# A change to a kernel

A Trainium2 kernel in raw Bass. Each change is traced through the code before it is run; then its result is given, and at the end why.

## The inputs

From the reference program:

~~~python
D_MODEL = 1024
BATCH = 1
SEQ = 256
DEPTH = 2
GRID_W = 64
CTX_LEN = 256
N_MIXERS = 3
D_FF = 4 * D_MODEL
DEEPNORM_ALPHA = (2 * DEPTH) ** 0.25
DEEPNORM_BETA = (8 * DEPTH) ** -0.25
LN_EPS = 1e-5
RMS_EPS = 1e-6
GLA_HEADS = 4
GLA_DK = D_MODEL // 2
GLA_DV = D_MODEL
GLA_HK = GLA_DK // GLA_HEADS
GLA_HV = GLA_DV // GLA_HEADS
GLA_RANK = 16
GLA_GATE_NORM = 16.0
GLA_CHUNK = 64
GLA_IN = 2 * GLA_DK + 2 * GLA_DV + 2 * GLA_RANK
SSD_DI = 2 * D_MODEL
SSD_HEADDIM = 64
SSD_HEADS = SSD_DI // SSD_HEADDIM
SSD_GROUPS = 8
SSD_REP = SSD_HEADS // SSD_GROUPS
SSD_STATE = 128
SSD_CONV = 5
SSD_CHUNK = 64
SSD_GN = SSD_GROUPS * SSD_STATE
SSD_CONV_DIM = SSD_DI + 2 * SSD_GN
SSD_IN = SSD_DI + SSD_CONV_DIM + 2 * SSD_HEADS
HY_ORDER = 2
HY_SHORT = 3
HY_EMB = 33
HY_FW = 64
HY_DECAY_TARGET = 1e-2
HY_FAST_DECAY = 0.3
HY_SLOW_DECAY = 1.5
HY_FILTER_GAIN = 0.05
HEAD_DIM = 64
ROPE_BASE = 10000.0
EPS = 1e-6
NEG_INF = -1e30
Q_BLOCK = 128
NA_HEADS = 8
NA_WIN_R = 8
NA_WIN_C = 16
def setup_inputs(seed=0):
    out = dict(first_inputs(seed))
    for name, value in second_inputs(seed + 1).items():
        if name != "x":
            out[name + "_2"] = value
    return out
def setup_inputs(seed=0):
    import zlib
    import numpy as np
    out = dict(_drawn_inputs(seed))
    spreads = {}
    factors = {'gla_b_a2': 5.122,
     'gla_norm': 8.0,
     'ssd_conv_b': 8.0,
     'ssd_d': 8.0,
     'ssd_norm': 8.0,
     'na_rpb_2': 8.0,
     'na_q_g_2': 8.0,
     'na_k_g_2': 8.0,
     'mla_cq_g_2': 8.0,
     'mla_ckv_g_2': 6.794,
     'mla_q_g_2': 8.0,
     'mla_k_g_2': 8.0,
     'diff_q_g_2': 8.0,
     'diff_k_g_2': 8.0,
     'diff_lk1_2': 5.045,
     'diff_lq2_2': 8.0,
     'diff_lk2_2': 3.063,
     'diff_subln_g_2': 3.768}
    for name, (base, spread) in spreads.items():
        noise = np.random.default_rng([zlib.crc32(name.encode()), seed]).standard_normal(out[name].shape)
        drawn = base * np.exp(spread * noise) if base else spread * noise
        out[name] = __import__('jax').numpy.asarray(drawn.astype(out[name].dtype))
    for name, factor in factors.items():
        out[name] = (out[name] * factor).astype(out[name].dtype)
    return out
~~~

## The kernel

This version passes the check below. Parts that the changes do not touch are left out, as marked.

~~~python
import math
from contextlib import ExitStack, contextmanager, nullcontext
import concourse.bass as bass
from concourse import mybir
from concourse.alu_op_type import AluOpType as ALU
F32 = mybir.dt.float32
F32R = mybir.dt.float32r
U8 = mybir.dt.uint8
ACT = mybir.ActivationFunctionType
AX_X = mybir.AxisListType.X
P = 128
D = 1024
KD = D // P
NCTX = 256
NLAT = 256
T = NCTX + NLAT
TT = T // P
CTX, LAT, ALL = (0, NCTX), (NCTX, T), (0, T)
ROW = 64
NCH = T // ROW
DEPTH = 2
# ... lines 22 to 25 left out
GH, GDK, GDV = 4, 128, 256
# ... lines 27 to 35 left out
NAH, MLH, DFH = 8, 8, 4
MQK, MNOPE, MROPE = 96, 64, 32
QL, KVL = 384, 256
BANKS = (0, 1, 2, 3)
RAW = 4
RING = 4
SLOT = 1024
VK = SLOT // 512
VS = KD // VK
FIRST = 3
# ... lines 46 to 51 stand in the diff
SHARED = {"halves_ready": "unit_scaled", "rank_rounded": "hat_edges", "norm_summed": "tables_made", "roped": "hat_factors", "mixed_gated": "maps_combined", "mixed_squared": "rows_final", "power_added": "rows_ready", "vectors_added": "unit_made", "group_summed": "unit_scaled", "group_turned": "top_made", "group_flat": "top_ready",
          "group_copied": "prob_ready", "group_biased": "prob_scaled", "group_shifted": "prob_turned",
          "second_made": "layer_normed", "tile_weighed": "rows_turned", "weighed_added": "rows_final", "weights_squared": "maps_combined", "power_ready": "slabs_in_0_3", "power_rates": "slabs_in_0_4", "power_spread": "values_mixed", "pairs_ready": "slabs_in_0_0", "second_copied": "scaled", "slabs_in_1_0": "values_mixed",
# ... lines 55 to 58 left out
QUAD = 32
# ... lines 60 to 63 left out
class Build:
# ... lines 65 to 86 left out
        self.joint = None
    def sem(self, name):
        name = SHARED.get(name, name)
        if name not in self.sems:
            self.sems[name] = self.ctx.enter_context(self.nc.semaphore(name))
            self.total[name] = self.base[name] = 0
        return self.sems[name]
    def tick(self, name, by=1):
        sem = self.sem(name)
        self.total[SHARED.get(name, name)] += by * self.times
        return sem
    def nth(self, name, n):
        self.sem(name)
        return self.base[SHARED.get(name, name)] + n
# ... lines 101 to 110 left out
        self.joint = None
    def plan(self, phase, sources, ends, engine, low=None, banks=BANKS, narrow=()):
        first, t0 = len(self.slots), len(self.tiles)
        for n, (src, kt, w) in enumerate(sources):
            part = low if isinstance(low, str) or low is None else low[n]
# ... lines 116 to 131 left out
                self.release.append(("product_done", len(self.tiles)))
# ... lines 133 to 146 left out
        _, kt, w, _ = self.slots[n]
        return self.wslots[:, n % RAW, 0:kt * w].rearrange("p (k w) -> p k w", k=kt)
    def part(self, buffer, n):
        _, kt, w, _ = self.slots[n]
# ... lines 151 to 156 left out
    def low(self, n):
        return self.paired(self.whi_r, n)[:, :, 1, :] if self.slots[n][2] == QUAD else self.part(self.wlo_r, n)
    def stream(self, sp, phase, ahead=False):
        first, count, _, _ = self.phases[phase]
# ... lines 161 to 175 left out
    def weights_split(self, n):
        return self.sem(f"weights_split_{self.slots[n][3]}"), self.split_nth[n]
# ... lines 178 to 188 left out
    def split_weights(self, engine, name, upto):
        upto = min(upto, len(self.slots) - 1)
        for n in range(self.next_split[name], upto + 1):
            if self.slots[n][3] == name:
                engine.wait_ge(self.sem("weights_rounded"), self.round_nth[n])
                engine.tensor_tensor(self.low(n), self.slot(n), self.high(self.whi, n), ALU.subtract)\
                    .then_inc(self.tick(f"weights_split_{name}"), 1)
        self.next_split[name] = max(self.next_split[name], upto + 1)
    def last_slot(self, g):
        return self.tiles[g][0]
    def passes(self, n, cols, parts):
        hi, lo = self.part(self.whi_r, n), self.part(self.wlo_r, n)
        out = []
        for k in range(self.slots[n][1]):
            xh, xl = parts(k)
            out += [(hi[:, k, cols], xh), (hi[:, k, cols], xl), (lo[:, k, cols], xh)]
        return out
# ... lines 206 to 212 left out
    def input(self, cols):
        return lambda k: (self.UH_r[:, k, cols[0]:cols[1]], self.UL_r[:, k, cols[0]:cols[1]])
    def evacuated(self, g):
        _, engine, nth = self.tiles[g]
        return self.sem(f"evacuated_{engine}"), nth + 1
    def reads_out(self, g):
        return self.tick(f"evacuated_{self.tiles[g][1]}")
    def bank(self, g):
        return self.psum[:, self.banks[g][0], :]
# ... lines 222 to 224 left out
    def product(self, pe, g, out_of, pairs, first=True, last=True, frees=True):
        if first:
            self.wait_bank(pe, g)
        for i, (l, r) in enumerate(pairs):
            ins = pe.matmul(out_of(self.bank(g)), l, r, start=first and i == 0, stop=last and i == len(pairs) - 1,
                            skip_group_check=not (first and last))
        if last:
            ins.then_inc(self.tick("product_done"), 1)
        elif frees:
            ins.then_inc(self.tick("weights_used"), 1)
    def first_products(self, pe, n, g, cols, beside=None):
# ... lines 236 to 241 left out
            pe.wait_ge(self.sem("input_split"), self.nth("input_split", k + 1))
# ... lines 243 to 253 left out
                pe.wait_ge(self.sem("input_split"), self.nth("input_split", k + 1))
# ... lines 255 to 265 left out
    def products(self, pe, phase, j, cols, parts):
        s0, _, t0, _ = self.phases[phase]
        pe.wait_ge(*self.weights_split(s0 + j))
        self.product(pe, t0 + j, lambda x: x[:, cols[0]:cols[1]], self.passes(s0 + j, slice(0, P), parts))
# ... lines 270 to 279 left out
        s0, _, t0, _ = self.phases[phase]
        n, g0 = s0 + s, t0 + s // VS * TT
# ... lines 282 to 286 left out
    def first_products_by_token(self, pe, phase, beside):
        s0, _, t0, _ = self.phases[phase]
# ... lines 289 to 294 left out
            pe.wait_ge(self.sem("input_split"), self.nth("input_split", 1))
# ... lines 296 to 301 left out
        for s in range(VS):
# ... lines 303 to 307 left out
            for i in range(VK):
# ... lines 309 to 311 left out
                pe.wait_ge(self.sem("input_split"), self.nth("input_split", k + 1))
                for j in range(TT):
                    xh, xl = self.tokens(k, j)
                    self.product(pe, t0 + j, lambda x: x, [(xh, hi[:, i, :]), (xl, hi[:, i, :]), (xh, lo[:, i, :])],
                                 first=k == 0, last=k == KD - 1, frees=i == VK - 1 and j == TT - 1)
# ... lines 317 to 330 left out
        b.psum = ctx.enter_context(nc.psum_tensor("psum", [P, 8, 512], F32))
        b.wslots = b.sb(ctx, "wslots", [P, RAW, SLOT])
        b.eps = b.sb(ctx, "eps", [P, 2])
# ... lines 334 to 338 left out
        b.H2 = b.sb(ctx, "h2", [P, KD, T])
        b.ident = b.sb(ctx, "ident", [P, P])
        b.snake = b.sb(ctx, "snake", [P, P])
        b.ones = b.sb(ctx, "ones", [P, P])
        b.half_ones = b.sb(ctx, "half_ones", [P, P])
        b.cols = b.sb(ctx, "cols", [P, 5, P])
        b.mod1 = b.sb(ctx, "mod1", [P, DEPTH, 48, 2])
        b.mod2 = b.sb(ctx, "mod2", [P, DEPTH, 24, 2])
        b.small = b.sb(ctx, "small", [P, 2 * AM])
# ... lines 348 to 373 left out
C_ADAB, C_DTB, C_ALOG = (2, 0), (2, 96), (2, 97)
# ... lines 375 to 379 left out
def make_plan(b):
# ... lines 381 to 389 left out
    def feature_major(phase, w, engine="act", low="pool", banks=BANKS, narrow=()):
        s = tiles(w, KD)
        b.plan(phase, s, [1] * len(s), engine, low, banks, narrow)
    def token_major(phase, w, low="pool"):
# ... lines 394 to 424 left out
    z0, g0 = 3744, 5280
    def mix(l, r):
        a, u = g0 + r * D, d["w_br_2"][l, r]
        gate = tiles(d["w_in_2"][l][:, a:a + D], KD)
        pairs = [x for i in range(KD // 2) for x in (gate[2 * i], gate[2 * i + 1],
                                                     (u[:, 2 * i * P:2 * (i + 1) * P], BW // P, 2 * P))]
        b.plan(f"mix{l}_{r}", pairs, [1, 1, 2] * (KD // 2), ["act", "act", "dve"] * (KD // 2), "dve",
               MIX_BANKS if r < 2 else BANKS, range(len(pairs)) if l == DEPTH - 1 else ())
# ... lines 433 to 439 stand in the diff
        s = [x for a, e in ((1536, 1920), (1920, 2176), (2208 - QUAD, 2208), (z0 + BW, z0 + 2 * BW)) for x in tiles(w[:, a:e], KD)]
        b.plan(f"latent{l}", s, [1] * len(s), ["dve"] * RANKS + ["act"] * (len(s) - RANKS), "pool", LATENT_BANKS,
               (0, 1, 2, *range(RANKS + 1, len(s))) if own else ())
# ... lines 443 to 453 left out
def ada_step(b, pe, phase, i, bank, own=False):
    s0, _, t0, _ = b.phases[phase]
    r, k = divmod(i, KD)
    blk = 1 if phase == "ada_scan" else 0
    if k == 0 and r and not own:
        pe.wait_ge(*b.evacuated(t0 + r - 1))
# ... lines 460 to 463 left out
        ins = pe.matmul(b.psum[32 * q:32 * q + 32, bank, :], b.ada_c[:, blk, k, :],
                        b.slot(n)[:, 0, q % 2 * 512:(q % 2 + 1) * 512], start=k == 0, stop=k == KD - 1,
                        skip_group_check=True)
        if q % 2 and not (k == KD - 1 and q == 3):
            ins.then_inc(b.tick("weights_used"), 1)
    if k == KD - 1:
        ins.then_inc(b.tick("product_done"), 1)
def ada_copy(b, act, phase, r, bank):
    g = b.phases[phase][2] + r
    act.wait_ge(b.sem("product_done"), g + 1)
    act.wait_ge(b.sem("vectors_turned"), ADA_ROUND[phase] + r)
    act.activation(b.ada_flat[:], b.psum[:, bank, :], ACT.Copy).then_inc(b.reads_out(g), 1)
def ada_turn(b, pe, phase, r, bank):
    pe.wait_ge(*b.evacuated(b.phases[phase][2] + r))
    for t in range(4):
        ins = pe.transpose(b.psum[:, bank, t * P:(t + 1) * P], b.ada_flat[:, t * P:(t + 1) * P], b.ident[:])
# ... lines 480 to 482 left out
def ada_finish(b, engine, r, src):
# ... lines 484 to 487 left out
    bias = b.cols[:, where[0], where[1] + m0:where[1] + m0 + AM].rearrange("p (q t) -> p q t", q=4)
# ... lines 489 to 501 left out
        elif not blk and vec in (2, 5):
            engine.tensor_scalar(v, v, 1.0 / ALPHA, None, ALU.mult).then_inc(b.tick("vectors_shifted"), 1)
class VectorSums:
# ... lines 505 to 507 left out
        self.SUM, self.TURNED = banks
# ... lines 509 to 524 left out
    def add(self, dve, m):
# ... lines 526 to 528 left out
        A = len(self.accs)
# ... lines 530 to 532 left out
        for v in range(2):
            acc, c = self.accs[g % A][:, 2 * v:2 * v + 2, :], b.ada_c[:, self.vectors[g][0], k, v:v + 1]
# ... lines 535 to 565 left out
        src = self.b.psum[:, self.TURNED, :].rearrange("p (t v h w) -> p h t v w", t=4, v=2, h=2)
# ... lines 567 to 586 left out
        bias = b.cols[:, where[0], at:at + KD].rearrange("p (h t) -> p h t", h=2).unsqueeze(3).broadcast_to([P, 2, KD // 2, 2])
# ... lines 588 to 596 left out
        elif not blk and vec in (2, 5):
            engine.tensor_scalar(v, v, 1.0 / ALPHA, None, ALU.mult)
def idle_work(b, pe, bank, n, w=4):
    for _ in range(n):
        pe.matmul(b.psum[:, bank, 0:w * P], b.ident[:], b.ones[:].unsqueeze(1).broadcast_to([P, w, P]), start=True, stop=True)
# ... lines 602 to 693 left out
            act.wait_ge(b.sem("product_done"), g + 1)
# ... lines 695 to 701 left out
        src = b.psum[:, self.TURNED[z], 0:2 * P].rearrange("p (t a c w) -> p a c t w", t=2, a=2, c=2)
        bias = b.cols[:, C_ADAB[0], C_ADAB[1]:C_ADAB[1] + 2 * KD]
# ... lines 704 to 785 left out
        scale = b.cols[:, C_ADAB[0], C_ADAB[1] + KD:C_ADAB[1] + 2 * KD]
# ... lines 787 to 797 left out
        engine.wait_ge(b.sem("input_split"), b.nth("input_split", k - 1))
# ... lines 799 to 804 left out
        ins = dve.tensor_scalar(b.raw[:, k % 2, a:e], b.H1[:, k, a:e], b.mod1[:, l, sc + k, v:v + 1],
                                b.mod1[:, l, sh + k, v:v + 1], ALU.mult, ALU.add)
# ... lines 807 to 815 left out
def residual(b, dve, l, gate, seg, g, m, rate=None, ahead=AHEAD):
    b.split_weights(dve, "dve", b.last_slot(g) + ahead)
    dve.wait_ge(b.sem("product_done"), g + 1)
    src = b.bank(g)
    if rate is not None:
        src, (a, e) = rate[1], seg
# ... lines 822 to 828 left out
        ins = dve.scalar_tensor_tensor(b.H1[:, m, a:e], src[:, a:e], b.mod1[:, l, gate * KD + m, v:v + 1],
                                       b.H1[:, m, a:e], ALU.mult, ALU.add)
    ins.then_inc(b.reads_out(g), 1)
class LayerSums:
    SHIFT, SUM, SQUARES = 4, 5, 6
    RING = 4
    def __init__(self, b, st, l, gate, seg, g0, late, rate=None, sq=None, acc=None):
        self.b, self.l, self.gate, self.seg, self.g0, self.late = b, l, gate, seg, g0, late
        self.n = seg[1] - seg[0]
        self.shift = b.sb(st, "ln_shift", [P, self.n])
        self.sq = b.sb(st, "ln_sq", [P, self.RING, self.n]) if sq is None else sq
        self.acc = b.sb(st, "ln_acc", [P, 2, self.n]) if acc is None else acc[:, :, 0:self.n]
        self.rate = None if rate is None else (rate[:], b.sb(st, "ln_scaled", [P, T]))
    def tile(self, m):
        return self.b.H1[:, m, self.seg[0]:self.seg[1]]
# ... lines 844 to 889 left out
        def add_square(m):
            if m >= 2:
                dve.wait_ge(b.sem("squares_summed"), b.nth("squares_summed", m - 1))
            dve.wait_ge(b.sem("tile_squared"), b.nth("tile_squared", m + 1))
            dve.tensor_tensor(self.acc[:, 1, :], self.sq[:, 0, :] if m == 1 else self.acc[:, 1, :], self.sq[:, m % self.RING, :],
                              ALU.add).then_inc(b.tick("squares_summed"), 1)
# ... lines 896 to 922 left out
        super().__init__(b, st, l, gate, seg, g0, late, sq=sq, acc=acc)
        self.w0 = (2 * l + 1) * KD
# ... lines 925 to 985 left out
        def add_square(m):
            if m >= 2:
                dve.wait_ge(b.sem("squares_summed"), b.nth("squares_summed", m - 1))
            dve.wait_ge(b.sem("tile_squared"), b.nth("tile_squared", m + 1))
            dve.tensor_tensor(self.acc[:, 1, :], self.sq[:, 0, :] if m == 1 else self.acc[:, 1, :], self.sq[:, m % self.RING, :],
                              ALU.add).then_inc(b.tick("squares_summed"), 1)
# ... lines 992 to 1019 left out
    act.activation(x, x, ACT.Identity, bias=column(b, C_LNB, w), scale=column(b, C_LNG, w)).then_inc(b.tick("layer_normed"), 1)
def layer_norm_stage(b, l, i, seg, follow, room=None, bring=None):
    a, e = seg
    n = e - a
    nt = n // P
    MEAN, SUM, SQUARES, RATE = 4, 5, 6, 7
    parts = [(v, x) for v, x in enumerate((LAT, CTX)) if seg == ALL or v == 0]
    w0 = (2 * l + i) * KD
    st = ExitStack()
    with st:
        stat = b.sb(st, "ln_stat", [P, 3, TT])
# ... lines 1031 to 1034 left out
        def tile(k):
            return b.H1[:, k, a:e]
        with b.stage() as block:
            @block.sync
            def _(sp):
                if bring:
                    bring(sp)
                b.load(sp, follow[2] + RING + RAW - 1)
            @block.tensor
            def _(pe):
                def spread(bank, row):
                    for t in range(nt):
                        ins = pe.transpose(b.psum[:, bank, t * P:(t + 1) * P], stat[:, row, t:t + 1].broadcast_to([P, P]), b.ident[:])
                    return ins
                pe.wait_ge(b.sem("mean_ready"), b.nth("mean_ready", 1))
                spread(MEAN, 0).then_inc(b.tick("mean_spread"), 1)
                pe.wait_ge(b.sem("rates_ready"), b.nth("rates_ready", 1))
# ... lines 1052 to 1061 left out
                    act.wait_ge(b.sem("scaled"), b.nth("scaled", k + 1))
# ... lines 1063 to 1074 left out
                    dve.tensor_tensor(tile(k), tile(k), b.psum[:, RATE, 0:n], ALU.mult).then_inc(b.tick("scaled"), 1)
# ... lines 1076 to 1084 left out
                dve.wait_ge(b.sem("deviation_ready"), b.nth("deviation_ready", 1))
# ... lines 1086 to 1088 left out
                dve.wait_ge(b.sem("rate_spread"), b.nth("rate_spread", 1))
# ... lines 1090 to 1109 left out
def layer_input_norm(b):
    a, e = LAT
    nt = NLAT // P
    MEAN, SUM, SQUARES, RATE, POWER = 4, 5, 6, 7, 5
    n0, _, g0, _ = b.phases["na_qk0"]
    w0 = 3 * KD
# ... lines 1116 to 1118 left out
        stat = b.sb(st, "in_stat", [P, 9, 2])
# ... lines 1120 to 1124 left out
        def tile(k):
            return b.H1[:, k, a:e]
        with b.stage() as block:
            @block.sync
            def _(sp):
                b.load(sp, n0 + RING + RAW - 1)
            @block.tensor
            def _(pe):
                def spread(bank, src):
                    for t in range(nt):
                        ins = pe.transpose(b.psum[:, bank, a + t * P:a + (t + 1) * P], src[:, t:t + 1].broadcast_to([P, P]),
                                           b.ident[:])
                    return ins
# ... lines 1138 to 1140 left out
                pe.wait_ge(b.sem("rates_ready"), b.nth("rates_ready", 1))
# ... lines 1142 to 1153 left out
                    act.wait_ge(b.sem("scaled"), b.nth("scaled", k + 1))
# ... lines 1155 to 1180 left out
                    dve.tensor_tensor(tile(k), tile(k), b.psum[:, RATE, a:e], ALU.mult).then_inc(b.tick("scaled"), 1)
# ... lines 1182 to 1184 left out
                        dve.wait_ge(b.sem("input_split"), b.nth("input_split", k - 1))
# ... lines 1186 to 1205 left out
                dve.wait_ge(b.sem("deviation_ready"), b.nth("deviation_ready", 1))
                dve.reciprocal(var, var).then_inc(b.tick("rates_ready"), 1)
                dve.wait_ge(b.sem("rates_ready"), b.nth("rates_ready", 1))
# ... lines 1209 to 1214 left out
                dve.wait_ge(b.sem("deviation_ready"), b.nth("deviation_ready", 2))
                dve.reciprocal(power, power).then_inc(b.tick("power_rates"), 1)
                dve.wait_ge(b.sem("rate_spread"), b.nth("rate_spread", 1))
# ... lines 1218 to 1254 left out
        u0, _, t0, _ = b.phases[f"ffn{l}_up0"]
# ... lines 1256 to 1395 left out
            def _(pool):
                if second:
                    for g in range(len(vectors.vectors)):
                        vectors.finish(pool, g, True)
                else:
                    sums.pool_weights(pool)
# ... lines 1402 to 1520 left out
            def _(pool):
                front.pool(pool)
                pool.memset(wa[:], 0.0).then_inc(b.tick("padded"), 1)
                pool.memset(reset[:], 1.0).then_inc(b.tick("reset_ready"), 1)
                pool.wait_ge(b.sem("reset_ready"), b.nth("reset_ready", 1))
                pool.memset(reset[:].rearrange("p (c r) -> p c r", r=P)[:, :, 0:1], 0.0).then_inc(b.tick("reset_ready"), 1)
# ... lines 1527 to 1677 left out
def gla_core(b, qk, v, cum, oT, stat):
    d = b.dram
    qT, kT = qk[:, :, 0, :], qk[:, :, 1, :]
    INV = 1.0 / GATE_NORM
# ... lines 1682 to 1742 left out
            def _(sp):
                sp.wait_ge(b.sem("vectors_added"), b.nth("vectors_added", 0))
                sp.wait_ge(b.sem("gate_summed"), b.nth("gate_summed", 0))
                sp.dma_start(wide_masks, d["c_gla_masks"].rearrange("p (z n k) -> p z n k", z=2, k=P))\
                    .then_inc(b.tick("masks_in", 16), 16)
                sp.dma_start(diag2[:], d["c_diag2"]).then_inc(b.tick("masks_in", 16), 16)
                b.stream(sp, "ada_core")
# ... lines 1750 to 1959 left out
            def _(pool):
                def finish_vectors(r):
                    pool.wait_ge(b.sem("vectors_copied"), b.nth("vectors_copied", r + 1))
                    ada_finish(b, pool, 1 + r, vec)
                for r in range(2):
                    finish_vectors(r)
# ... lines 1966 to 2065 left out
            def _(sp):
                b.stream(sp, "gla_out")
# ... lines 2068 to 2168 left out
def ssd_project(b, xs, bt, bT, cT, z, s, tok, dskip, rows, pick, unit, hide):
    d = b.dram
    R = 2 * SH
# ... lines 2172 to 2189 left out
            def _(sp):
                sp.dma_start(dskip[:], d["ssd_d"][0:1, :].broadcast_to([P, SH]))\
                    .then_inc(b.tick("scan_constants_in", 16), 16)
                for phase in ("ssd_dt", "ssd_z", "ssd_xbc"):
                    b.stream(sp, phase)
# ... lines 2195 to 2217 left out
            def _(pool):
                b.split_weights(pool, "pool", x0 + xn - 1)
# ... lines 2220 to 2345 left out
    def spread(ap):
        return ap.unsqueeze(2).broadcast_to([P, SH, SHD])
# ... lines 2348 to 2365 left out
            def _(sp):
                b.stream(sp, "ada_scan")
# ... lines 2368 to 2587 left out
def ssd_out(b, y, yh, yl, power):
# ... lines 2589 to 2591 left out
    with st:
# ... lines 2593 to 2598 left out
        with b.stage() as block:
            w0, _, wt, wn = b.phases["ssd_out"]
            SUM = 4
            @block.sync
            def _(sp):
                b.stream(sp, "ssd_out")
            @block.tensor
            def _(pe):
                def passes(s):
                    k0 = s % 2 * KD
                    return b.passes(w0 + s, slice(0, P), lambda k: (yh_r[:, k0 + k, :], yl_r[:, k0 + k, :]))
                def first_product(f):
# ... lines 2611 to 2614 left out
                    b.product(pe, wt, lambda x: x[:, NCTX:T], passes(s)[3 * k:3 * k + 3], first=f == 0, last=f == NF - 1,
                              frees=k == KD - 1)
# ... lines 2617 to 2630 left out
            def _(act):
# ... lines 2632 to 2643 left out
                act.activation(rate[:], b.psum[:, SUM, 0:NLAT], ACT.Sqrt, bias=b.eps[:, 1:2], scale=1.0 / SDI)\
                    .then_inc(b.tick("deviation_ready"), 1)
# ... lines 2646 to 2652 left out
                last = b.last_slot(wt + wn - 1)
# ... lines 2654 to 2658 left out
            def _(dve):
# ... lines 2660 to 2675 left out
                dve.wait_ge(b.sem("deviation_ready"), b.nth("deviation_ready", 1))
                dve.reciprocal(rate[:], rate[:]).then_inc(b.tick("rates_ready"), 1)
                dve.wait_ge(b.sem("rates_ready"), b.nth("rates_ready", 1))
                sums.vector(dve)
def attention_layer(b, l, out):
    last = l == DEPTH - 1
    seg = LAT if last else ALL
    st = ExitStack()
    with st:
        o = b.sb(st, "att_o", [P, 3, BW // P, T])
        with ExitStack() as heads:
# ... lines 2687 to 2693 stand in the diff
            with ExitStack() as latent:
                at = b.nc.sbuf_base
# ... lines 2696 to 2706 left out
                with ExitStack() as fill:
                    attend_pairs(b, l, 1, n, last, MixFill(b, fill, l, 0, seg, o))
            project_heads(b, l, "diff", seg, {**m, "z": o[:, 2]})
# ... lines 2710 to 2722 stand in the diff
        stat = b.sb(st, "in_stat", [P, TT])
        raw = b.sb(st, "in_raw", [P, 2, NLAT])
        with b.stage() as block:
            @block.sync
            def _(sp):
# ... lines 2728 to 2758 stand in the diff
                    (c, d), v, k = units[u]
# ... lines 2760 to 2779 stand in the diff
    if n >= 2:
        pe.wait_ge(b.sem("deviation_ready"), b.nth("deviation_ready", n - 1))
    w = cols[1] - cols[0]
    pe.matmul(b.psum[0:rows, 4 + n % 2, 0:w], ones, sq[0:rows, n % 2, 0:w], start=True, stop=True)\
        .then_inc(b.tick("square_added"), 1)
def square_for_norm(b, pool, n, g, x, sq, rows, cols):
    pool.wait_ge(*b.evacuated(g))
# ... lines 2787 to 2789 left out
    pool.tensor_tensor(sq[0:rows, n % 2, 0:w], x, x, ALU.mult).then_inc(b.tick("squared"), 1)
def deviation_for_norm(b, act, n, rstd, rows, cols, width):
# ... lines 2792 to 2795 left out
    act.activation(rstd[0:rows, n % 2, 0:w], b.psum[0:rows, 4 + n % 2, 0:w], ACT.Sqrt,
                         bias=b.eps[0:rows, 1:2], scale=1.0 / width).then_inc(b.tick("deviation_ready"), 1)
def scale_for_norm(b, dve, n, x, rstd, rows, cols, gain):
    w = cols[1] - cols[0]
    r = rstd[0:rows, n % 2, 0:w]
    dve.wait_ge(b.sem("deviation_ready"), b.nth("deviation_ready", n + 1))
    dve.reciprocal(r, r).then_inc(b.tick("dve_step"), 1)
# ... lines 2803 to 2819 left out
def project_heads(b, l, kind, seg, m):
    d = b.dram
    rope = kind == "diff"
    gains = (C_NAQ, C_NAK) if kind == "na" else (C_DFQ, C_DFK)
    st = ExitStack()
    with st:
        sq = b.sb(st, "head_sq", [P, 2, T])
        rstd = b.sb(st, "head_rstd", [P, 2, T])
        if rope:
            tab = b.sb(st, "rope_tab", [P, 2, NLAT])
            turn = b.sb(st, "rope_turn", [P, P])
# ... lines 2831 to 2836 stand in the diff
            return (m["q"] if n < 4 else m["k"])[:, n % 4, NCTX:T]
        with b.stage() as block:
            q0, _, qt, _ = b.phases[f"{kind}_qk{l}"]
            v0, _, vt, _ = b.phases[f"{kind}_v{l}"]
            z0, _, zt, _ = b.phases[f"{kind}_z{l}"]
            @block.sync
            def _(sp):
                if rope:
                    sp.wait_ge(b.sem("scores_ready"), b.nth("scores_ready", 0))
                    sp.dma_start(tab[:], d["c_rope_diff"]).then_inc(b.tick("rope_in", 16), 16)
                    sp.dma_start(turn[:], d["c_turn_diff"]).then_inc(b.tick("rope_in", 16), 16)
                for x in ("qk", "v", "z"):
                    b.stream(sp, f"{kind}_{x}{l}")
            @block.gpsimd
            def _(pool):
                for n in range(8):
                    b.split_weights(pool, "pool", q0 + n + AHEAD)
                    square_for_norm(b, pool, n, qt + n, tile(n), sq, P, cols[n])
                b.split_weights(pool, "pool", z0 + 3 + AHEAD)
# ... lines 2856 to 2873 stand in the diff
                        if j == 0:
                            pe.wait_ge(b.sem("rope_in"), b.nth("rope_in", 32))
                            pe.wait_ge(b.sem("lam_products"), b.nth("lam_products", 1))
                            pe.wait_ge(b.sem("deviation_ready"), b.nth("deviation_ready", 8))
# ... lines 2878 to 2882 left out
            def _(act):
# ... lines 2884 to 2892 stand in the diff
                for n in range(5, 8):
                    deviation_for_norm(b, act, n, rstd, P, cols[n], 64)
                b.round_weights(act, v0 + VS - 1 + AHEAD)
                for j in range(TT):
                    act.wait_ge(b.sem("product_done"), vt + j + 1)
                    act.activation(m["v"][:, j, :], b.bank(vt + j), ACT.Copy).then_inc(b.reads_out(vt + j), 1)
                if rope:
                    act.wait_ge(*b.evacuated(sum(b.phases[f"mix{l}_0"][2:]) - 1))
                for j in range(4):
                    b.round_weights(act, b.last_slot(zt + j) + AHEAD)
                    act.wait_ge(b.sem("product_done"), zt + j + 1)
                    act.activation(m["z"][:, j, seg[0]:seg[1]], b.bank(zt + j)[:, seg[0]:seg[1]], ACT.Silu)\
                        .then_inc(b.reads_out(zt + j), 1)
# ... lines 2906 to 2909 left out
            def _(dve):
                if rope:
# ... lines 2912 to 2917 stand in the diff
                    dve.wait_ge(b.sem("rope_in"), b.nth("rope_in", 32))
# ... lines 2919 to 2931 left out
def project_latent(b, l, seg, m, c):
# ... lines 2933 to 2939 left out
    units = [("q", j) for j in (latent if seg == LAT else latent + context)]
# ... lines 2941 to 2946 left out
    with st:
        room = b.H1[:].rearrange("p k t -> p (k t)")
        x = room[:, 0:3 * MLH * MQK].rearrange("p (i h c) -> p i h c", i=3, h=MLH)
        sq = room[:, 3 * MLH * MQK:5 * MLH * MQK].rearrange("p (i n) -> p i n", i=2)
# ... lines 2951 to 2955 left out
        pairs = b.sb(st, "mla_pairs", [2 * QUAD, MROPE])
# ... lines 2957 to 2969 left out
        def halves(y):
# ... lines 2971 to 2978 left out
            def _(sp):
                sp.wait_ge(b.sem("square_added"), b.nth("square_added", 0))
                sp.dma_start(tab[:], d["c_rope_mla"]).then_inc(b.tick("rope_in", 16), 16)
                sp.dma_start(turn[:], d["c_turn_mla"]).then_inc(b.tick("rope_in", 16), 16)
                for y in ("uq", "ukv"):
                    b.stream(sp, f"mla_{y}{l}")
# ... lines 2985 to 3214 left out
def attend_pairs(b, l, r, m, last, fill):
# ... lines 3216 to 3218 left out
    PAIRS = 4
# ... lines 3220 to 3632 left out
def attend_maps(b, l, m, last, fill):
# ... lines 3634 to 3653 left out
    with st:
# ... lines 3655 to 3661 left out
        with b.stage() as block:
            @block.sync
            def _(sp):
                b.load(sp, fill.end + RAW - 1)
# ... lines 3666 to 3729 left out
            def _(act):
                def exps(n):
                    for a in range(2):
# ... lines 3733 to 3735 left out
                        act.activation(prob[:, n % 2, a, 0:keys(n)], b.psum[:, SCORE[a], 0:keys(n)], ACT.Exp,
                                       bias=top[:, n % 2, a, 1:2], scale=scale, accum_out=den[:, n % 2, a:a + 1])\
# ... lines 3738 to 3759 left out
            def _(pool):
                fill.pool(pool, 0, fill.steps)
            @block.vector
            def _(dve):
# ... lines 3764 to 3792 left out
                def subnorm(gq):
                    dve.wait_ge(b.sem("deviation_ready"), b.nth("deviation_ready", gq + 1))
                    x = ss[:, gq, :]
                    dve.reciprocal(x, x).then_inc(b.tick("dve_step"), 1)
# ... lines 3797 to 3825 left out
def merge(b, l, seg, o, out):
# ... lines 3827 to 3829 left out
    with st:
# ... lines 3831 to 3833 left out
        oh = b.sb(st, "merge_o_hi", [P, BW // P, T])
        ol = b.sb(st, "merge_o_lo", [P, BW // P, T])
# ... lines 3836 to 3842 stand in the diff
            final = b.sb(st, "final", [P, KD, NLAT])
            tok = b.sb(st, "out_tokens", [P, 2, D])
            PIECES = ((0, 4), (4, KD - 1), (KD - 1, KD))
        with b.stage() as block:
            first = b.phases[f"mix{l}_2"][0]
            w0, _, wt, _ = b.phases[f"merge{l}"]
# ... lines 3849 to 3860 left out
            def _(pe):
# ... lines 3862 to 3864 left out
                def turn(j):
                    pe.wait_ge(*b.evacuated(wt + j))
                    if j >= 4:
                        pe.wait_ge(b.sem("tile_copied"), b.nth("tile_copied", j - 3))
# ... lines 3869 to 3891 stand in the diff
                act.wait_ge(b.sem("gated"), b.nth("gated", 0))
# ... lines 3893 to 3895 left out
                for j in range(KD):
                    if j < KD - 1:
                        act.wait_ge(b.sem("branch_added"), b.nth("branch_added", j + 1))
                    else:
                        act.wait_ge(b.sem("last_added"), b.nth("last_added", 1))
# ... lines 3901 to 3905 left out
                for j in range(KD):
                    b.round_weights(act, w0 + j + AHEAD)
                    if not norm:
# ... lines 3909 to 3918 stand in the diff
            @block.gpsimd
            def _(pool):
                for t in range(2 * KD - 1):
                    mix_pool(b, pool, l, 2, t, seg, y, tmp)
                if norm:
                    b.split_weights(pool, "pool", w0 + KD + FIRST - 1)
            @block.vector
            def _(dve):
                b.split_weights(dve, "dve", first + 1)
                split_branch(b, dve, o, oh, ol_r, 2, seg, 1)
                def split_sum(j):
                    dve.wait_ge(b.sem("input_rounded"), b.nth("input_rounded", j + 1))
                    dve.tensor_tensor(b.UL_r[:, j, a:e], y[:, j, a:e], b.UH[:, j, a:e], ALU.subtract)\
                        .then_inc(b.tick("input_split"), 1)
# ... lines 3933 to 3938 left out
                dve.wait_ge(*b.evacuated(b.phases[f"mix{l}_2"][2] + 2 * KD - 1))
                dve.tensor_tensor(y[:, j, a:e], y[:, j, a:e], tmp[:, j % 2, a:e], ALU.add).then_inc(b.tick("last_added"), 1)
                for j in range(KD - 3, KD):
                    split_sum(j)
                def add_square(j):
                    dve.wait_ge(b.sem("norm_squared"), b.nth("norm_squared", j + 1))
                    if j == 0:
                        ins = dve.tensor_copy(acc[:], sq[:, 0, :])
                    else:
                        dve.wait_ge(b.sem("norm_added"), b.nth("norm_added", j))
                        ins = dve.tensor_tensor(acc[:], acc[:], sq[:, j % 2, :], ALU.add)
# ... lines 3950 to 3960 stand in the diff
                                               for w in (final[:, j, :], x, y2))
                                if odd:
# ... lines 3963 to 3969 stand in the diff
    with st:
        tok = b.sb(st, "out_tokens", [P, 2, D])
# ... lines 3972 to 3998 left out
            def _(sp):
                sp.wait_ge(b.sem("output_ready"), b.nth("output_ready", 4))
                sp.dma_start(out[0].rearrange("(t p) n -> p t n", p=P), tok[:]).then_inc(b.tick("stored", 16), 16)
                for name, ap in (dump(b) if dump else {}).items():
                    sp.dma_start(b.dram[name], ap).then_inc(b.tick("stored", 16), 16)
                sp.wait_ge(b.sem("stored"), b.all("stored"))
# ... lines 4005 to 4072 left out
~~~

## The check

Each version is built for the chip and then run in the instruction-level simulator with its race detector on. The run must end, and the outputs must be finite and agree with the reference within bounds. A version can fail by a data race, a semaphore race, a deadlock, NaN or inf, wrong values, a read of memory that it has not written, or a refusal by the build. The simulator fills memory that was never written with NaN and refuses most reads of bytes that still belong to an earlier tile.

## Change 1, to the kernel above

~~~diff
--- before.py
+++ after.py
@@ -46,6 +46,7 @@
 CONTEXT_FIRST = 5
 AHEAD = 3
 MIX_BANKS = (1, 2, 3)
+NORM_BANKS = (5, 7)
 LATENT_BANKS = (1, 2)
 RANKS = (QL + KVL) // P
 AM = 2 * SLOT // P
@@ -433,7 +434,7 @@
     for l in range(DEPTH):
         w = d["w_in_2"][l]
         own = l == DEPTH - 1
-        feature_major(f"na_qk{l}", w[:, 0:1024], low="pool" if own else ["dve"] * RING + ["pool"] * (KD - RING),
+        feature_major(f"na_qk{l}", w[:, 0:1024], low=["dve" if n < RING and not own or FIRST <= n <= RING + 1 and own else "pool" for n in range(KD)],
                       narrow=range(4) if own else ())
         token_major(f"na_v{l}", w[:, 1024:1536])
         feature_major(f"na_z{l}", w[:, z0:z0 + BW], narrow=range(4) if own else ())
@@ -2687,7 +2688,7 @@
             qk = b.sb(heads, "att_qk", [P, 2 * BW // P, T])
             m = {"q": qk[:, 0:BW // P], "k": qk[:, BW // P:], "v": b.sb(heads, "att_v", [P, TT, BW])}
             if l:
-                input_norm(b, l)
+                input_norm(b, l, m["q"])
             else:
                 layer_input_norm(b)
             project_heads(b, l, "na", seg, {**m, "z": o[:, 0]})
@@ -2710,13 +2711,11 @@
             with ExitStack() as fill:
                 attend_maps(b, l, {**m, "z": o[:, 2], "rows": o[:, 0, 0], "squares": o[:, 0, 1]}, last, MixFill(b, fill, l, 1, seg, o))
         merge(b, l, seg, o, out)
-def input_norm(b, l):
+def input_norm(b, l, q):
     n0, _, g0, _ = b.phases[f"na_qk{l}"]
-    SUM, RATE = 5, 6
-    parts = [(LAT, 0)] if l == 0 else [(LAT, 0), (CTX, 1)]
-    a, e = LAT if l == 0 else ALL
-    nt = (e - a) // P
-    units = [(part, v, k) for part, v in parts for k in range(KD)]
+    RATE = (6, 5)
+    halves = [(LAT, 0, NORM_BANKS[0]), (CTX, 1, NORM_BANKS[1])]
+    units = [(cols, v, k) for cols, v, _ in halves for k in range(KD)]
     st = ExitStack()
     with st:
         b.sb(st, "heads_room", [P, 4, T])
@@ -2728,31 +2727,30 @@
                 b.load(sp, n0 + RING + RAW - 1)
             @block.tensor
             def _(pe):
-                def spread():
-                    pe.wait_ge(b.sem("rates_ready"), b.nth("rates_ready", 1))
-                    for t in range(nt):
-                        ins = pe.transpose(b.psum[:, RATE, a + t * P:a + (t + 1) * P], stat[:, t:t + 1].broadcast_to([P, P]),
-                                           b.ident[:])
+                for v, ((c, d), _, _) in enumerate(halves):
+                    pe.wait_ge(b.sem("rates_ready"), b.nth("rates_ready", v + 1))
+                    for t in range(c // P, d // P):
+                        ins = pe.transpose(b.psum[:, RATE[v], t * P:(t + 1) * P], stat[:, t:t + 1].broadcast_to([P, P]), b.ident[:])
                     ins.then_inc(b.tick("rate_spread"), 1)
-                if l == 0:
-                    b.part_products(pe, n0, g0, CTX, [CONTEXT_FIRST], True, False)
-                    spread()
-                    b.part_products(pe, n0, g0, CTX, range(CONTEXT_FIRST + 1, KD), True, False)
-                    b.part_products(pe, n0, g0, LAT, range(KD), False, True)
-                else:
-                    spread()
-                    b.first_products(pe, n0, g0, [LAT] * FIRST)
+                idle_work(b, pe, 4, 4, 2)
+                b.first_products(pe, n0, g0, [LAT] * FIRST)
             @block.scalar
             def _(act):
-                if l:
-                    act.wait_ge(b.sem("norm_summed"), b.nth("norm_summed", 0))
-                act.activation(stat[:, 0:nt], b.psum[:, SUM, 0:nt], ACT.Sqrt, bias=b.eps[:, 1:2], scale=1.0 / D)\
-                    .then_inc(b.tick("deviation_ready"), 1)
-                b.round_weights(act, n0 + RING - 1)
+                for v, ((c, d), _, bank) in enumerate(halves):
+                    act.wait_ge(b.sem("norm_summed"), b.nth("norm_summed", v - 1))
+                    x = slice(c // P, d // P)
+                    act.activation(stat[:, x], b.psum[:, bank, x], ACT.Sqrt, bias=b.eps[:, 1:2], scale=1.0 / D)\
+                        .then_inc(b.tick("deviation_ready"), 1)
                 for u, ((c, d), v, k) in enumerate(units):
                     act.wait_ge(b.sem("scaled"), b.nth("scaled", u + 1))
                     act.activation(b.UH_r[:, k, c:d], raw[:, u % 2, :], ACT.Identity, bias=b.mod2[:, l, k, v:v + 1])\
                         .then_inc(b.tick("input_rounded"), 1)
+                    if u == 1:
+                        b.round_weights(act, n0 + RING - 1)
+                    if u == KD + 2:
+                        act.wait_ge(b.sem("product_done"), g0 + 1)
+                        act.activation(q[:, 0, LAT[0]:LAT[1]], b.bank(g0)[:, LAT[0]:LAT[1]], ACT.Copy).then_inc(b.reads_out(g0), 1)
+                        b.round_weights(act, n0 + RING)
             @block.vector
             def _(dve):
                 def split(u):
@@ -2760,20 +2758,24 @@
                     dve.wait_ge(b.sem("input_rounded"), b.nth("input_rounded", u + 1))
                     dve.scalar_tensor_tensor(b.UL_r[:, k, c:d], raw[:, u % 2, :], b.mod2[:, l, k, v:v + 1], b.UH[:, k, c:d],
                                              ALU.add, ALU.subtract).then_inc(b.tick("input_split"), 1)
-                dve.wait_ge(b.sem("deviation_ready"), b.nth("deviation_ready", 1))
-                dve.reciprocal(stat[:, 0:nt], stat[:, 0:nt]).then_inc(b.tick("rates_ready"), 1)
-                dve.wait_ge(b.sem("rate_spread"), b.nth("rate_spread", 1))
+                for v, ((c, d), _, _) in enumerate(halves):
+                    x = stat[:, c // P:d // P]
+                    dve.wait_ge(b.sem("deviation_ready"), b.nth("deviation_ready", v + 1))
+                    dve.reciprocal(x, x).then_inc(b.tick("rates_ready"), 1)
                 for u, ((c, d), v, k) in enumerate(units):
+                    if k == 0:
+                        dve.wait_ge(b.sem("rate_spread"), b.nth("rate_spread", v + 1))
                     if u >= 2:
                         dve.wait_ge(b.sem("input_split"), b.nth("input_split", u - 1))
                     dve.scalar_tensor_tensor(raw[:, u % 2, :], b.H2[:, k, c:d], b.mod2[:, l, KD + k, v:v + 1],
-                                             b.psum[:, RATE, c:d], ALU.mult, ALU.mult).then_inc(b.tick("scaled"), 1)
+                                             b.psum[:, RATE[v], c:d], ALU.mult, ALU.mult).then_inc(b.tick("scaled"), 1)
+                    if u == KD:
+                        b.split_weights(dve, "dve", n0 + RING - 1)
+                    if u == KD + 4:
+                        b.split_weights(dve, "dve", n0 + RING)
                     if u:
                         split(u - 1)
                 split(len(units) - 1)
-            @block.gpsimd
-            def _(pool):
-                b.split_weights(pool, "pool", n0 + RING - 1)
 def sum_for_norm(b, pe, n, ones, sq, cols):
     rows = ones.shape[0]
     pe.wait_ge(b.sem("squared"), b.nth("squared", n + 1))
@@ -2831,6 +2833,8 @@
             tmp = b.sb(st, "rope_tmp", [P, 2, NLAT])
             prod = b.sb(st, "lam_prod", [64, 2])
         cols = [seg] * 4 + [ALL] * 4
+        joint = kind == "na" and l == DEPTH - 1
+        lag = 3 if joint else 2
         def tile(n):
             return (m["q"] if n < 4 else m["k"])[:, n % 4, cols[n][0]:cols[n][1]]
         def latents(n):
@@ -2856,18 +2860,24 @@
             @block.tensor
             def _(pe):
                 for n in range(8):
-                    if n == 4 and not rope:
+                    if n == 4 and not rope and not joint:
                         pe.wait_ge(b.sem("input_split"), b.nth("input_split", 0))
                     if rope and b.banks[qt + n][0] == 0:
                         pe.wait_ge(b.sem("gated"), b.nth("gated", 0))
-                    if rope or n >= FIRST:
+                    if joint and n == 4:
+                        pairs = b.passes(q0 + n, slice(0, P), b.input(ALL))
+                        pe.wait_ge(*b.weights_split(q0 + n))
+                        for k in range(KD):
+                            pe.wait_ge(b.sem("input_split"), b.nth("input_split", k + 1 - KD))
+                            b.product(pe, qt + n, lambda x: x, pairs[3 * k:3 * k + 3], first=k == 0, last=k == KD - 1, frees=False)
+                    elif rope or n >= FIRST:
                         b.products(pe, f"{kind}_qk{l}", n, cols[n], b.input(cols[n]))
-                    if n >= 2:
-                        sum_for_norm(b, pe, n - 2, b.half_ones[:], sq, cols[n - 2])
+                    if n >= lag:
+                        sum_for_norm(b, pe, n - lag, b.half_ones[:], sq, cols[n - lag])
                 for s in range(VS):
                     b.products_by_token(pe, f"{kind}_v{l}", s, b.tokens)
-                    if s < 2:
-                        sum_for_norm(b, pe, 6 + s, b.half_ones[:], sq, cols[6 + s])
+                    if s < lag:
+                        sum_for_norm(b, pe, 8 - lag + s, b.half_ones[:], sq, cols[8 - lag + s])
                 for j in range(4):
                     b.products(pe, f"{kind}_z{l}", j, seg, b.input(seg))
                     if rope:
@@ -2884,9 +2894,10 @@
                 b.round_weights(act, q0 + 1)
                 for n in range(8):
                     b.round_weights(act, b.last_slot(qt + n) + AHEAD)
-                    act.wait_ge(b.sem("product_done"), qt + n + 1)
-                    act.activation(tile(n), b.bank(qt + n)[:, cols[n][0]:cols[n][1]], ACT.Copy)\
-                        .then_inc(b.reads_out(qt + n), 1)
+                    if n or not joint:
+                        act.wait_ge(b.sem("product_done"), qt + n + 1)
+                        act.activation(tile(n), b.bank(qt + n)[:, cols[n][0]:cols[n][1]], ACT.Copy)\
+                            .then_inc(b.reads_out(qt + n), 1)
                     if n >= 3:
                         deviation_for_norm(b, act, n - 3, rstd, P, cols[n - 3], 64)
                 b.round_weights(act, v0 + VS - 1)
@@ -2912,6 +2923,8 @@
                     c = b.cols[0:64, C_LAM[0], C_LAM[1]:C_LAM[1] + 8].rearrange("p (a b l) -> p a b l", a=2, b=2)
                     dve.tensor_tensor(prod[:], c[:, :, 0, l], c[:, :, 1, l], ALU.mult)\
                         .then_inc(b.tick("lam_products"), 1)
+                if joint:
+                    b.split_weights(dve, "dve", q0 + RING + 1)
                 for n in range(8):
                     scale_for_norm(b, dve, n, tile(n), rstd, P, cols[n], column(b, gains[n // 4], l))
                 if rope:
@@ -3836,7 +3849,7 @@
         oh_r, ol_r = oh[:].bitcast(F32R), ol[:].bitcast(F32R)
         norm = l < DEPTH - 1
         if norm:
-            SUM = 5
+            HALVES = ((LAT, NORM_BANKS[0]), (CTX, NORM_BANKS[1]))
             sq = b.sb(st, "norm_sq", [P, 2, T])
             acc = b.sb(st, "norm_acc", [P, T])
         else:
@@ -3869,23 +3882,36 @@
                     for t in range(2):
                         ins = pe.transpose(b.psum[:, 4 + j % 4, t * P:(t + 1) * P], final[:, j, t * P:(t + 1) * P], b.ident[:])
                     ins.then_inc(b.tick("tile_turned"), 1)
+                def token_sums(src, first):
+                    for h, ((c, d), bank) in enumerate(HALVES):
+                        if not first:
+                            pe.wait_ge(b.sem("norm_squared"), b.nth("norm_squared", KD + h))
+                        for t in range(c // P, d // P):
+                            ins = pe.matmul(b.psum[:, bank, t:t + 1], src[:, t * P:(t + 1) * P], b.ones[:, 0:1],
+                                            start=first and t == c // P, stop=not first and t == d // P - 1, skip_group_check=True)
+                        if not first:
+                            ins.then_inc(b.tick("norm_summed"), 1)
+                def last_product():
+                    g = wt + KD - 1
+                    pe.wait_ge(*b.weights_split(w0 + KD - 1))
+                    pairs = b.passes(w0 + KD - 1, slice(0, P), b.input(seg))
+                    b.product(pe, g, lambda x: x[:, a:e], pairs[0:18], last=False, frees=False)
+                    pe.wait_ge(b.sem("norm_added"), b.nth("norm_added", KD - 1))
+                    token_sums(acc, True)
+                    b.product(pe, g, lambda x: x[:, a:e], pairs[18:], first=False)
                 for j in range(FIRST, KD):
-                    b.products(pe, f"merge{l}", j, seg, b.input(seg))
+                    if norm and j == KD - 1:
+                        last_product()
+                    else:
+                        b.products(pe, f"merge{l}", j, seg, b.input(seg))
                     if not norm:
                         for i in range(FIRST) if j == FIRST else (j - 1,):
                             turn(i)
                 if not norm:
                     turn(KD - 1)
                 if norm:
-                    pe.wait_ge(b.sem("norm_added"), b.nth("norm_added", KD - 1))
-                    for t in range(TT):
-                        pe.matmul(b.psum[:, SUM, t:t + 1], acc[:, t * P:(t + 1) * P], b.ones[:, 0:1],
-                                  start=t == 0, stop=False, skip_group_check=True)
-                    pe.wait_ge(b.sem("norm_squared"), b.nth("norm_squared", KD))
-                    for t in range(TT):
-                        ins = pe.matmul(b.psum[:, SUM, t:t + 1], sq[:, (KD - 1) % 2, t * P:(t + 1) * P], b.ones[:, 0:1],
-                                        start=False, stop=t == TT - 1, skip_group_check=True)
-                    ins.then_inc(b.tick("norm_summed"), 1)
+                    idle_work(b, pe, 4, 3, 2)
+                    token_sums(sq[:, (KD - 1) % 2, :], False)
             @block.scalar
             def _(act):
                 mix_scalar(b, act, l, 2, 0, seg, sig)
@@ -3909,10 +3935,18 @@
                         for i in range(FIRST) if j == FIRST + 1 else (j - 2,) if j > FIRST + 1 else ():
                             copy(i)
                     else:
-                        act.wait_ge(*b.evacuated(wt + j))
                         if j >= 2:
                             act.wait_ge(b.sem("norm_added"), b.nth("norm_added", j - 1))
-                        act.activation(sq[:, j % 2, :], b.H2[:, j, :], ACT.Square).then_inc(b.tick("norm_squared"), 1)
+                        if j < KD - 1:
+                            act.wait_ge(*b.evacuated(wt + j))
+                            act.activation(sq[:, j % 2, :], b.H2[:, j, :], ACT.Square).then_inc(b.tick("norm_squared"), 1)
+                            continue
+                        act.activation(b.small[:, 30:31], b.eps[:, 1:2], ACT.Sqrt)
+                        act.wait_ge(b.sem("last_added"), b.nth("last_added", 2))
+                        for (c, d), _ in HALVES:
+                            if (c, d) == CTX:
+                                act.wait_ge(*b.evacuated(wt + j))
+                            act.activation(sq[:, j % 2, c:d], b.H2[:, j, c:d], ACT.Square).then_inc(b.tick("norm_squared"), 1)
                 if not norm:
                     copy(KD - 2)
                     copy(KD - 1)
@@ -3950,11 +3984,15 @@
                     ins.then_inc(b.tick("norm_added"), 1)
                 for j in range(KD):
                     b.split_weights(dve, "dve", b.last_slot(wt + j) + AHEAD)
+                    if norm and j == KD - 1:
+                        add_square(j - 1)
                     dve.wait_ge(b.sem("product_done"), wt + j + 1)
                     for v, (s, t) in enumerate((LAT, CTX)):
                         x, y2, gain = b.bank(wt + j)[:, s:t], b.H2[:, j, s:t], b.mod2[:, l, 2 * KD + j, v:v + 1]
                         if norm:
                             ins = dve.scalar_tensor_tensor(y2, x, gain, y2, ALU.mult, ALU.add)
+                            if j == KD - 1 and v == 0:
+                                ins.then_inc(b.tick("last_added"), 1)
                         elif v == 0:
                             for odd in range(2):
                                 row, x2, y3 = (w.rearrange("p (t i r) -> p t i r", i=2, r=ROW)[:, :, odd, :]
@@ -3963,7 +4001,7 @@
                                     row = row[:, :, ::-1]
                                 ins = dve.scalar_tensor_tensor(row, x2, gain, y3, ALU.mult, ALU.add)
                     ins.then_inc(b.reads_out(wt + j), 1)
-                    if norm and j:
+                    if norm and 0 < j < KD - 1:
                         add_square(j - 1)
 def store_stage(b, src, out, dump):
     st = ExitStack()
~~~

### Trace

1. Hunks in order, no judgement:
- `NORM_BANKS = (5, 7)` is new.
- Plan of `na_qk{l}`: for l=1, slots 3, 4, 5 get low parts from "dve" and 0, 1, 2, 6, 7 from "pool"; for l=0, 0..3 dve and 4..7 pool, as before.
- `input_norm(b, l, m["q"])`: the new operand is a view of `att_qk`.
- `input_norm`: halves (LAT, 0, bank 5), (CTX, 1, bank 7); rates in banks 6 and 5; idle matmuls in bank 4; tile g0 evacuated here; weight rounding moved and dve splits added; gpsimd block removed.
- `project_heads`: `joint`, `lag = 3`, product 4 cut by k, tile 0 not copied again, a dve split added.
- `merge`: sums in banks 5 and 7, last product cut in two, LAT/CTX squares of tile 7, `last_added` raised a second time, a Sqrt into `b.small[:, 30:31]`, `add_square(6)` moved.

2. Is every low part of na_qk1 still split? In `merge`, pool runs `split_weights(pool, "pool", w0 + KD + FIRST - 1)`. As merge is followed by n0 = w0+8, this reaches n0+2: pool slots 0, 1, 2. Act there rounds `w0 + j + AHEAD`, at j=7 w0+10 = n0+2. Slot 3 is split by dve at u==8, slot 4 at u==12, slot 5 by `split_weights(dve, "dve", q0 + RING + 1)`. Slots 6 and 7 are split by pool at n=3 and n=4 of `q0 + n + AHEAD`. The removed pool block only added slot 3. No hole, and each engine keeps ascending order.

3. Merge, the square chain. Act for j=0..6 waits `norm_added` j-1, evacuation, then squares: `norm_squared` 1..7. Dve runs `add_square(j-1)` for j=1..6 (adds 0..5) and at j=7 `add_square(6)` before waiting for product_done wt+8. PE issues pairs 0:18 of product 7, waits `norm_added` 7, then finishes the product. Could this be a cycle? add_square(6) needs square 6, which needs evacuation of tile 6 and norm_added 5, both behind dve by then. Dve's split call at j=7 waits for nothing: the only slot left to it, w0+10, is pool's. No cycle.

4. The cut product: 24 pairs, 18 + 6. The second call has `first=False`, so start is false and it accumulates; product_done rises once. The intervening token sums go to banks 5 and 7, so they clear no bits in the product's bank (0..3).

5. Token sums. LAT: c//P=2, d//P=4, bank 5 columns 2, 3; CTX: bank 7 columns 0, 1. Start is set only on the first matmul in each bank; the second finds its column's bit clear and overwrites. The later pass has start false and adds. The Trainium skill on PSUM describes exactly this: `first_mm` clears the bank's bits, and later groups overwrite on disjoint columns. Idle matmuls in bank 4 clear nothing in 5 or 7.

6. Tile 7 squares. `last_added`: 1 from the y add, 2 from dve at v==0. Act waits 2 before squaring LAT, evacuation before CTX; `norm_squared` becomes 8 and 9. PE waits KD+0 and KD+1. sq index 1 was last read by add_square(5), and act waited `norm_added` 6, which is that add. The PE reads columns 256:512 while act writes 0:256: disjoint.

7. `b.small[:, 30:31]`: width 2*AM = 32, in bounds; eps is initialised. Other uses of `small` are in left-out lines. By here act has waited on dve results from late merge; the printed lines show no concurrent user.

8. input_norm head. `norm_summed` was raised twice, so nth(v-1) means base-1, then base: LAT sums, then CTX. Act reads bank 5 while PE may write bank 7: different banks. stat[:, 2:4] then stat[:, 0:2]. Dve issues both reciprocals before any unit. PE writes rate LAT to bank 6 columns 256:512 and rate CTX to bank 5 columns 0:256 only after rates_ready 2. Act read bank 5 for deviation 1, which precedes deviation 2 by ACT's FIFO queue and rates_ready 1 by semaphore, which PE also waited on. Dve reads the bank only after `rate_spread` 2. No collision.

9. H2 reads by dve: LAT units follow rate_spread 1, which follows norm_squared 8 and last_added 2; CTX units follow rate_spread 2, behind the evacuation of wt+7. UH writes also follow merge's last product through `last_added` 2. Ordered.

10. Act at u==10: waits product_done g0+1. PE needs input_split 8, i.e. split(7), issued by dve in trip u=8. Before it dve waits for rounding of n0+3, done by act at u==1. That rounding needs ring position of w0+7, already multiplied. Dve trip 8 also needs rate_spread 2, issued on PE before first_products. Act then rounds n0+4 in the position freed by g0. Dve at u==12 waits on this; split(10) needed input_rounded 11, issued before act's product wait. No deadlock.

11. Evacuation: `q[:, 0, LAT[0]:LAT[1]]` equals tile(0) of project_heads for seg LAT, and the later copy is skipped by `if n or not joint`. `reads_out(g0)` rises once, first among act's tiles. att_qk lies outside the norm's temporaries. Merge's buffers may overlap it, but product g0 comes after merge's reads.

12. Do stages overlap, and is bank 5 safe then? Dve reads bank 5 until unit 15; PE goes on into project_heads. With lag 3, sum(0) goes to bank 4 at n=3; sum(1) goes to bank 5 at n=4, after the k loop waited input_split base-7..base+0. Base counts 16 units, so all CTX units were read. Lag 2 would have put sum(1) at n=3. The new lag closes it.

13. Could pool overwrite `raw` or `stat` through head_sq? `heads_room` [P, 4, T] reserves exactly sq plus rstd, 2T + 2T, so the norm's buffers lie beyond. Closed.

14. Lag 3 cycles. PE n=3..7 gives sums 0..4; s=0,1,2 (VS=4) gives 5, 6, 7. Act trip n takes deviation n-3 after sum(n-3) of PE trip n, then 5..7 after the v rounding. Pool splits slot 7 at n=4 after square(3), which by the visible pacing needs sum(1). v0+2 at pool n=7 follows square(6), needing sum(4) at PE n=7; v0+3 follows square(7), needing sum(5) at s=0, and is used at s=3. No cycle. Product 4's bank, that of product 0, was freed in input_norm.

15. Product 4 waits its split once, start at k=0, product_done at k=7, `frees=False` in between: one increment as planned. Dve's split of q0+5 needs act trip 2, before any deviation; no cycle.

16. Weighing: no fault found. The riskiest new access is PE's reuse of bank 5 while dve may still read the CTX rate; `b.nth("input_split", k + 1 - KD)` with `lag = 3` closes it. Left-out uses of `small` and the bodies of `round_weights` and `load` remain the residual risk. The forecast is a pass.

Verdict before the run: it passes the check (chance of passing: 83 in 100).

### Result

The version passed the check.

## Why change 1 passed

A near version failed with a data race:

~~~text
PsumBankConflict: PSUM bank conflict (core 0): DVE READ(psum) and the earlier PE WRITE(psum) both use PSUM bank 6, partitions 0-31, and nothing orders them: the earlier instruction is PE instruction #9611 and engine DVE is only synchronized with PE instructions through #9609.
Prior Instruction I-20393 :  PE Matmult out=[dt.float32@psum_set+3200:[[4096, 128], [1, 128]]] in=[dt.float32@ident_set:[[128, 128], [1, 128]], dt.float32@in_stat_1_set+1:[[4, 128], [0, 128]]] start_tensor_calc=True stop_tensor_calc=True is_transpose=True tile_size=(128, 128) tile_position=(0, 0)  update:S[rate_spread]++1
[cut]
~~~

From that version to this one:

~~~diff
--- before.py
+++ after.py
@@ -2714,5 +2714,5 @@
 def input_norm(b, l, q):
     n0, _, g0, _ = b.phases[f"na_qk{l}"]
-    RATE = 6
+    RATE = (6, 5)
     halves = [(LAT, 0, NORM_BANKS[0]), (CTX, 1, NORM_BANKS[1])]
     units = [(cols, v, k) for cols, v, _ in halves for k in range(KD)]
@@ -2731,5 +2731,5 @@
                     pe.wait_ge(b.sem("rates_ready"), b.nth("rates_ready", v + 1))
                     for t in range(c // P, d // P):
-                        ins = pe.transpose(b.psum[:, RATE, t * P:(t + 1) * P], stat[:, t:t + 1].broadcast_to([P, P]), b.ident[:])
+                        ins = pe.transpose(b.psum[:, RATE[v], t * P:(t + 1) * P], stat[:, t:t + 1].broadcast_to([P, P]), b.ident[:])
                     ins.then_inc(b.tick("rate_spread"), 1)
                 idle_work(b, pe, 4, 4, 2)
@@ -2769,5 +2769,5 @@
                         dve.wait_ge(b.sem("input_split"), b.nth("input_split", u - 1))
                     dve.scalar_tensor_tensor(raw[:, u % 2, :], b.H2[:, k, c:d], b.mod2[:, l, KD + k, v:v + 1],
-                                             b.psum[:, RATE, c:d], ALU.mult, ALU.mult).then_inc(b.tick("scaled"), 1)
+                                             b.psum[:, RATE[v], c:d], ALU.mult, ALU.mult).then_inc(b.tick("scaled"), 1)
                     if u == KD:
                         b.split_weights(dve, "dve", n0 + RING - 1)
~~~

While DVE scales the LAT half, PE is already free to spread the CTX rates. It waits only `rates_ready` 2, and DVE issues both reciprocals before its first unit. `RATE = (6, 5)` keeps this legal: LAT rates are read in bank 6 and CTX rates are written in bank 5.

Bank 5 is free by then. ACT's read of the LAT sums raises `deviation_ready` 1, which DVE awaits before the reciprocals that PE awaits. DVE reads bank 5 only after `rate_spread` 2.

The near version had `RATE = 6` for both halves. Its message names a PE transpose at offset 3200 = 6 * 512 + 128, reading `in_stat` column 1: the second CTX transpose, in bank 6. DVE was synchronized only through #9609, which fits the last LAT transpose two instructions before #9611. The DVE reader is not printed; it is likely a LAT-unit read of `b.psum[:, RATE, c:d]`.

For such a read the columns are disjoint: 256:512 against 128:256. The rule comes from the message, and the Trainium skill's PSUM page agrees: two engines on one bank and quadrant need an order, whatever the columns.

On a chip. No chip run of this version is shown, and a pass in the simulator leaves that open.

The trace in hindsight. The forecast was right. Step 8 decided it by following banks 6 and 5 through `rates_ready` and `rate_spread`, though it never says that LAT reads overlap the CTX transposes.
Step 3, "Act for j=0..6 waits `norm_added` j-1": the wait exists only for j=2..6 there.
Step 12, "The new lag closes it", repeated in step 16: with lag 2, sum(1) still waits `squared`, which follows the evacuation of tile 1. ACT issues that after waiting `scaled` 16, so the last bank 5 rate read was already ordered.
Step 14's "needs sum(1)" rested on left-out lines of `square_for_norm`; steps 7 and 10 leaned on left-out uses of `small` and on `round_weights`. The pass settles those doubts for the simulator only.

To carry over. When a PSUM result is split into halves so that a reader starts after the first, check that the writer of the second half uses another bank or waits for the reader; disjoint columns in one bank and quadrant do not help.
